# A change to a kernel

A Trainium2 kernel in raw Bass. Each change is traced through the code before it is run; then its result is given, and at the end why.

## The inputs

From the reference program:

~~~python
D_MODEL = 1024
BATCH = 1
SEQ = 256
DEPTH = 2
D_MIX = D_MODEL
CONV_CH = D_MIX // 4
CONV_WIDTH = 31
MLA_HEADS = 6
MLA_NOPE = 64
MLA_ROPE = 32
MLA_V = 64
MLA_Q_RANK = 256
MLA_KV_RANK = 128
DIFF_HEADS = 6
DIFF_HD = 32
DIFF_V = 2 * DIFF_HD
IN_COLS = 2 * CONV_CH + MLA_Q_RANK + MLA_KV_RANK + MLA_ROPE + 3 * DIFF_HEADS * DIFF_V
D_FF = 2816
N_EXPERTS = 8
TOP_K = 2
N_DENSE = (DEPTH + 1) // 2
N_MOE = DEPTH // 2
Q_BLOCK = 128
ROPE_THETA = 10000.0
RMS_EPS = 1e-6
LN_EPS = 1e-5
kernel_name = 'hybrid_conv_mla_diffattn_moe'
_drawn_inputs = setup_inputs
def setup_inputs(seed: int = 0) -> dict:
    key = jax.random.key(seed)
    ks = list(jax.random.split(key, 32))
    def nrm(shape, scale):
        return scale * jax.random.normal(ks.pop(), shape, jnp.float32)
    def gain(shape):
        return 1.0 + nrm(shape, 0.02)
    D, C, L = D_MODEL, CONV_CH, DEPTH
    return {
        'x': nrm((BATCH, SEQ, D), 1.0),
        'attn_norm': gain((L, D)),
        'w_in': nrm((L, D, IN_COLS), D ** -0.5),
        'b_glu': nrm((L, 2 * C), 0.02),
        'w_dw': nrm((L, CONV_WIDTH, C), CONV_WIDTH ** -0.5),
        'b_dw': nrm((L, C), 0.02),
        'conv_ln_g': gain((L, C)),
        'conv_ln_b': nrm((L, C), 0.02),
        'w_pw': nrm((L, C, C), C ** -0.5),
        'b_pw': nrm((L, C), 0.02),
        'q_norm': gain((L, MLA_Q_RANK)),
        'w_uq': nrm((L, MLA_Q_RANK, MLA_HEADS * (MLA_NOPE + MLA_ROPE)), MLA_Q_RANK ** -0.5),
        'kv_norm': gain((L, MLA_KV_RANK)),
        'w_ukv': nrm((L, MLA_KV_RANK, MLA_HEADS * (MLA_NOPE + MLA_V)), MLA_KV_RANK ** -0.5),
        'lambda_q1': nrm((L, DIFF_HD), 0.1),
        'lambda_k1': nrm((L, DIFF_HD), 0.1),
        'lambda_q2': nrm((L, DIFF_HD), 0.1),
        'lambda_k2': nrm((L, DIFF_HD), 0.1),
        'diff_subln': gain((L, DIFF_V)),
        'w_out': nrm((L, D_MIX, D), D_MIX ** -0.5),
        'ffn_norm': gain((L, D)),
        'w_gate_dense': nrm((N_DENSE, D, D_FF), D ** -0.5),
        'w_up_dense': nrm((N_DENSE, D, D_FF), D ** -0.5),
        'w_down_dense': nrm((N_DENSE, D_FF, D), D_FF ** -0.5),
        'w_router': nrm((N_MOE, D, N_EXPERTS), D ** -0.5),
        'w_gate_exp': nrm((N_MOE, N_EXPERTS, D, D_FF), D ** -0.5),
        'w_up_exp': nrm((N_MOE, N_EXPERTS, D, D_FF), D ** -0.5),
        'w_down_exp': nrm((N_MOE, N_EXPERTS, D_FF, D), D_FF ** -0.5),
        'final_norm': gain((D,)),
    }
def setup_inputs(seed=0):
    import zlib
    import numpy as np
    out = dict(_drawn_inputs(seed))
    spreads = {}
    factors = {'b_glu': 3.384,
     'conv_ln_g': 3.262,
     'conv_ln_b': 9.226,
     'q_norm': 8.0,
     'kv_norm': 7.732,
     'final_norm': 26.765,
     'b_pw': 6.217,
     'diff_subln': 4.838,
     'ffn_norm': 3.218}
    for name, (base, spread) in spreads.items():
        noise = np.random.default_rng([zlib.crc32(name.encode()), seed]).standard_normal(out[name].shape)
        drawn = base * np.exp(spread * noise) if base else spread * noise
        out[name] = __import__('jax').numpy.asarray(drawn.astype(out[name].dtype))
    for name, factor in factors.items():
        out[name] = (out[name] * factor).astype(out[name].dtype)
    return out
~~~

## The kernel

This version passes the check below. Parts that the changes do not touch are left out, as marked.

~~~python
import math
from contextlib import ExitStack
import numpy as np
import concourse.bass as bass
from concourse import mybir
ALU = mybir.AluOpType
ACT = mybir.ActivationFunctionType
AX = mybir.AxisListType
F32 = mybir.dt.float32
F32R = mybir.dt.float32r
I32 = mybir.dt.int32
U32 = mybir.dt.uint32
P = 128
D = 1024
T = 256
TT = T // P
KT = D // P
# ... lines 18 to 22 left out
HEADS = 6
# ... lines 24 to 27 left out
NE = 8
# ... lines 29 to 40 left out
FC = 256
NCH = FF // FC
NFF = 3 * NCH
PIECE = 2048
RAW_A, RAW_M, SPLIT = 4, 11, 3
NA = 2 * (NIN + NOUT) + NFF
ITEMS_MAX = NE + 3
LAYER_PIECE0 = [0, NIN + NOUT + NFF]
# ... lines 49 to 58 left out
CA = 5
CS_U = 5
CS_TAPS = CS_U - 1 + TAPS * 2
# ... lines 62 to 68 stand in the diff
SETUP_V = 5 + 2 * LAYERS + HEADS
def ff_order():
    order = [("G", 0), ("U", 0)]
    for c in range(1, NCH):
        order += [("G", c), ("U", c), ("D", c - 1)]
# ... lines 74 to 77 left out
K_ID = 0
K_U = K_ID + P
K_IOTA = K_U + P
# ... lines 81 to 109 left out
def build(nc, a, out):
    with ExitStack() as ctx:
        region = [ctx]
        def sb(name, shape, dt=F32):
            return region[0].enter_context(nc.sbuf_tensor(name, shape, dt))
        def sem(name):
            return ctx.enter_context(nc.semaphore(name))
        bank = [ctx.enter_context(nc.psum_tensor(f"bank{i}", [P, 512], F32)) for i in range(8)]
# ... lines 118 to 121 left out
        xn = sb("xn", [P, TT, D])
        hT_hi = sb("hT_hi", [P, KT, T], F32R)
        hT_lo = sb("hT_lo", [P, KT, T], F32R)
# ... lines 125 to 129 left out
        ms = sb("ms", [P, TT])
        rstd = sb("rstd", [P, TT])
        half_neg = sb("half_neg", [P, 2 * HEADS])
# ... lines 133 to 140 stand in the diff
        w_uq = sb("w_uq", [P, 2, HEADS * QD])
        w_ukv = sb("w_ukv", [P, HEADS * KVD])
        tabs = sb("tabs", [P, K_END2])
# ... lines 144 to 192 left out
        mixers.close()
        region[0] = ctx
        raw_m = sb("raw_m", [P, RAW_M - RAW_A, PIECE])
# ... lines 196 to 201 stand in the diff
        idf = sb("idf", [P, TT, NE])
        gap = sb("gap", [P, TT])
        e2 = sb("e2", [P, TT])
        w_top = sb("w_top", [P, 3, TT])
        oh = sb("oh", [P, 2, TT, NE])
        gw = sb("gw", [P, 2, TT, NE])
        chosen = sb("chosen", [P, TT, NE])
        less1 = sb("less1", [P, TT, NE])
        pos = sb("pos", [P, TT, NE])
        pos_m = sb("pos_m", [P, TT, NE])
        pos_hi = sb("pos_hi", [P, TT, NE])
        cnt = sb("cnt", [P, NE])
# ... lines 214 to 219 left out
        it_i = sb("it_i", [P, 4], I32)
        pos_item = sb("pos_item", [P, TT, ITEMS_MAX + 1])
        g_item = sb("g_item", [P, TT, ITEMS_MAX + 1])
        p_col = sb("p_col", [P, TT])
        g_col = sb("g_col", [P, TT])
        onehot = sb("onehot", [P, TT, P], F32R)
        onehot_t = sb("onehot_t", [P, TT, P], F32R)
# ... lines 227 to 230 left out
        sel_hi = hT_hi[:, 0:4, :].rearrange("p a b -> p (a b)").rearrange("p (k s) -> p k s", k=KT)
        sel_lo = hT_lo[:, 0:4, :].rearrange("p a b -> p (a b)").rearrange("p (k s) -> p k s", k=KT)
        y_hi = hT_hi[:, 4:8, :].rearrange("p a b -> p (a b)")
        y_lo = hT_lo[:, 4:8, :].rearrange("p a b -> p (a b)")
        ident = consts[:, K_ID:K_ID + P]
        upper = consts[:, K_U:K_U + P]
        iota = consts[:, K_IOTA:K_IOTA + P]
# ... lines 238 to 247 left out
        gfin_in = sem("gfin_in")
# ... lines 249 to 254 left out
        setup_v = sem("setup_v")
        setup_a = sem("setup_a")
# ... lines 257 to 260 left out
        hT_mm = sem("hT_mm")
        hThi_done = sem("hThi_done")
        hTlo_done = sem("hTlo_done")
# ... lines 264 to 285 left out
        x_upd = sem("x_upd")
# ... lines 287 to 291 left out
        route_mm = sem("route_mm")
        route_v = sem("route_v")
        route_a = sem("route_a")
# ... lines 295 to 309 stand in the diff
        trunk_uses = [len(range(s, NA, RAW_A)) if s < RAW_A else 0 for s in range(RAW_M)]
        def expert_slot(i, j):
            s = j % RAW_M
            tile = raw_a[:, s, :] if s < RAW_A else raw_m[:, s - RAW_A, :]
            return tile, raw_in[s], 16 * (trunk_uses[s] + j // RAW_M + 1) + i * (16 * NFF // RAW_M)
        def in_piece_view(t, p):
            c = IN_PIECES[p][1]
            return t[:, 0:KT * c].rearrange("p (k n) -> p k n", k=KT)
        def ff_src(wg, wu, wd, kind, c):
            if kind == "D":
                return wd[c * FC:(c + 1) * FC, :].rearrange("(k p) n -> p k n", p=P)
            w = wg if kind == "G" else wu
# ... lines 322 to 343 left out
        def _(sp):
# ... lines 345 to 379 left out
            def expert_loads(e, i, first):
                for j, (kind, c) in enumerate(ORDER):
# ... lines 382 to 389 left out
                    if kind == "D":
                        src = a["w_down_exp"][0][one, c * FC:(c + 1) * FC, :].rearrange("e (k p) n -> p (e k) n", p=P)
                    else:
                        w = a["w_gate_exp" if kind == "G" else "w_up_exp"][0]
                        src = w[one, :, c * FC:(c + 1) * FC].rearrange("e (k p) n -> p (e k) n", p=P)
# ... lines 395 to 399 left out
            n_items = sp.value_load(it_i[0:1, 0:1], min_val=NE, max_val=ITEMS_MAX)
# ... lines 401 to 406 left out
        def _(pool):
# ... lines 408 to 416 left out
            pool.dma_start(wr[:], a["w_router"][0].rearrange("(k p) e -> p k e", p=P)).then_inc(params_in, 16)
# ... lines 418 to 427 left out
            for l in range(LAYERS):
                norm_pow(2 * l)
                if l > 0:
                    pool.wait_ge(x_upd, 8)
                    nc.gpsimd.memset(u_pad[:], 0.0).then_inc(const_set, 1)
                pool.wait_ge(od_step, OD_STEPS * l + 5)
                nc.gpsimd.tensor_tensor(o_rstd[:].rearrange("p h t -> p (h t)"), o_ms[:].rearrange("p h t -> p (h t)"),
                                        half_neg[:], ALU.pow).then_inc(od_pow, 1)
                if l == LAYERS - 1:
# ... lines 437 to 442 stand in the diff
            norm_pow(2 * LAYERS)
        def hi_of(n):
            return hi_ring[:, n % SPLIT, :]
# ... lines 446 to 448 left out
        def _(act):
            A = nc.scalar.activation
            def split(n):
# ... lines 452 to 456 left out
                A(hi_of(n)[:, 0:w], t[:, 0:w], ACT.Copy).then_inc(hi_ready, 1)
            def split_expert(i, j):
                t, s, v = expert_slot(i, j)
                act.wait_ge(s, v)
                act.wait_ge(piece_used, NA + j - SPLIT + 1 + i * NFF)
                A(hi_of(NA + j), t, ACT.Copy).then_inc(hi_ready, 1)
            def norm_squares(j, upd=None):
                for t in range(TT):
                    if upd is None:
                        act.wait_ge(x_in[t], 16)
                    else:
                        act.wait_ge(x_upd, upd + 2 * t + 2)
                    A(xn[:, t, :], x[:, t, :], ACT.Square, accum_out=ss[:, t:t + 1]).then_inc(sumsq, 1)
            def norm_evac(j, g0):
                for k in range(KT):
                    if k % 2 == 0:
                        act.wait_ge(hT_mm, 4 * j + k // 2 + 1)
                    A(hT_hi[:, k, :], bank[k // 2][:, (k % 2) * T:(k % 2 + 1) * T], ACT.Copy,
# ... lines 475 to 480 left out
            A(vecs[:], bank[4][:, 0:V_END], ACT.Copy).then_inc(setup_a, 1)
            act.wait_ge(setup_a, 1)
            for l in range(LAYERS):
# ... lines 484 to 489 left out
                norm_evac(2 * l, V_ATTN + KT * l)
                split(n0 + 2)
                if l == 0:
                    act.wait_ge(setup_t, 2)
# ... lines 494 to 500 stand in the diff
                    ins.then_inc(mid_act, 1)
                for p in range(NIN):
# ... lines 503 to 509 left out
                    elif p == 1:
                        if l == 0:
                            act.wait_ge(setup_v, 1)
# ... lines 513 to 516 left out
                    elif p == 2:
                        A(cq[:], b[:].rearrange("p (c t) -> p c t", c=2), ACT.Copy)
# ... lines 519 to 597 left out
                for m, r3 in enumerate((2, 1, 0)):
                    act.wait_ge(yT_mm, 3 * l + m + 1)
                    A(hT_hi[:, 2 + 2 * r3:4 + 2 * r3, :], bank[r3][:].rearrange("p (c t) -> p c t", c=2),
                      ACT.Copy).then_inc(cat_hi, 1)
# ... lines 602 to 604 left out
                if l == 0:
# ... lines 606 to 609 left out
                    for j, (kind, c) in enumerate(ORDER):
                        if j + 2 < NFF:
                            split(f0 + j + 2)
                        if kind == "U":
                            act.wait_ge(piece_used, dense_done("U", c))
# ... lines 615 to 618 left out
                            for f in range(2):
                                act.wait_ge(prod_done, 2 * c + f + 1)
                                if c >= 2:
                                    act.wait_ge(piece_used, dense_done("D", c - 2))
# ... lines 623 to 654 stand in the diff
                    tc = transposed_after(kind, c)
                    if tc is not None:
                        act.wait_ge(act_t, tc + 1 + i * NCH)
                        if tc >= 2:
                            act.wait_ge(piece_used, expert_done(i, "D", tc - 2))
                        A(m_hi[:, tc % 2, :, :], bank[2 + tc % 2][:, 0:2 * P].rearrange("p (f s) -> p f s", f=2),
                          ACT.Copy).then_inc(act_hi, 1)
                gather_evac(i + 1)
# ... lines 663 to 668 stand in the diff
            act.dma_start(out.rearrange("b (t p) d -> p (b t) d", p=P)[:, 0, :], xn[:, 0, :]).then_inc(out_sent, 16)
            act.dma_start(out.rearrange("b (t p) d -> p (b t) d", p=P)[:, 1, :], xn[:, 1, :]).then_inc(out_sent, 16)
        @block.vector
        def _(dve):
            V = nc.vector
            def split(n):
                w = trunk_width.get(n, PIECE)
                dve.wait_ge(hi_ready, n + 1)
                V.tensor_tensor(lo_of(n)[:, 0:w], raw_slot(n)[0][:, 0:w], hi_of(n)[:, 0:w].bitcast(F32),
                                ALU.subtract).then_inc(lo_ready, 1)
            def split_expert(i, j):
                dve.wait_ge(hi_ready, NA + j + 1 + i * NFF)
                V.tensor_tensor(lo_of(NA + j), expert_slot(i, j)[0], hi_of(NA + j).bitcast(F32),
                                ALU.subtract).then_inc(lo_ready, 1)
            def norm_ms(j):
                for t in range(TT):
                    dve.wait_ge(sumsq, TT * j + t + 1)
                    V.tensor_scalar(ms[:, t:t + 1], ss[:, t:t + 1], 1.0 / D, RMS_EPS, ALU.mult, ALU.add
                                    ).then_inc(ms_ready, 1)
            def norm_rows(j):
                for t in range(TT):
                    dve.wait_ge(rstd_ready, TT * j + t + 1)
                    V.tensor_scalar(xn[:, t, :], x[:, t, :], rstd[:, t:t + 1], None, ALU.mult).then_inc(xn_ready, 1)
            def norm_evac(j, g0):
                for k in range(KT):
                    dve.wait_ge(hThi_done, KT * j + 2 * (k // 2) + 2)
                    V.scalar_tensor_tensor(hT_lo[:, k, :], bank[k // 2][:, (k % 2) * T:(k % 2 + 1) * T],
                                           vecs[:, g0 + k:g0 + k + 1], hT_hi[:, k, :].bitcast(F32),
                                           ALU.mult, ALU.subtract).then_inc(hTlo_done, 1)
            def add_to_x(done, a, banks):
                for q in range(4):
# ... lines 700 to 704 left out
                    V.tensor_tensor(x[:, t, n * 512:(n + 1) * 512], x[:, t, n * 512:(n + 1) * 512], banks[q][:],
                                    ALU.add).then_inc(x_upd, 1)
# ... lines 707 to 709 left out
            dve.wait_ge(setup_a, 1)
            V.tensor_scalar(neg_vecs[:], vecs[:], -1.0, None, ALU.mult).then_inc(setup_v, 1)
            for l in range(LAYERS):
# ... lines 713 to 719 left out
                norm_evac(2 * l, V_ATTN + KT * l)
                split(n0 + 2)
                def setup():
                    dve.wait_ge(params_in, 16 * N_PARAMS)
                    V.tensor_tensor(lam_prod[:], lam_in[:, 0:4:2], lam_in[:, 1:4:2], ALU.mult).then_inc(setup_v, 1)
                    dve.wait_ge(setup_v, 2)
                    V.tensor_reduce(lam_dot[:], lam_prod[:], AX.X, ALU.add).then_inc(setup_v, 1)
                    for h in range(HEADS):
# ... lines 728 to 734 stand in the diff
                def setup_lambda():
                    dve.wait_ge(setup_a, 4)
                    V.tensor_tensor(neg_lam[:], lam_exp[:, 1], lam_exp[:, 0], ALU.subtract).then_inc(setup_v, 1)
                    dve.wait_ge(setup_v, SETUP_V - LAYERS)
                    for m in range(LAYERS):
                        li = 0.8 - 0.6 * math.exp(-0.3 * m)
                        V.tensor_scalar(neg_lam[:, m:m + 1], neg_lam[:, m:m + 1], -li, None, ALU.add).then_inc(setup_v, 1)
# ... lines 742 to 818 left out
                def normalise(g):
# ... lines 820 to 829 left out
                    src = bank[5 + g % 2][:, 0:P * un].rearrange("p (u t d) -> p u t d", u=un, t=2)
# ... lines 831 to 837 left out
                    else:
                        h0 = u0 - 2 * HEADS
# ... lines 840 to 899 left out
                for m, r3 in enumerate((2, 1, 0)):
# ... lines 901 to 903 left out
                    V.tensor_tensor(hT_lo[:, 2 + 2 * r3:4 + 2 * r3, :], bank[r3][:].rearrange("p (c t) -> p c t", c=2),
                                    hT_hi[:, 2 + 2 * r3:4 + 2 * r3, :].bitcast(F32), ALU.subtract).then_inc(cat_lo, 1)
# ... lines 906 to 908 left out
                if l == 0:
# ... lines 910 to 913 left out
                    for j, (kind, c) in enumerate(ORDER):
                        if j + 2 < NFF:
                            split(f0 + j + 2)
                        if kind == "U":
                            for f in range(2):
# ... lines 919 to 921 left out
                                V.tensor_tensor(d_prod[:, c % 2, f, :], bank[(c % 2) * 2 + f][:, T:2 * T],
                                                d_sg[:, c % 2, f, :], ALU.mult).then_inc(prod_done, 1)
                            for f in range(2):
                                dve.wait_ge(act_hi, 2 * c + f + 1)
                                V.tensor_tensor(d_lo[:, c % 2, f, :], d_prod[:, c % 2, f, :],
                                                d_hi[:, c % 2, f, :].bitcast(F32), ALU.subtract).then_inc(act_lo, 1)
# ... lines 928 to 937 stand in the diff
                ins.then_inc(route_v, 1)
# ... lines 939 to 945 stand in the diff
            assert rv[0] == RV_GAP
            for t in range(TT):
                step(V.max_index(idx[:, t, :], m8[:, t, :], lg[:, t, :]), wait=t == TT - 1)
            step(V.tensor_copy(idf[:], idx[:]))
            for t in range(TT):
                for m in range(2):
# ... lines 952 to 959 stand in the diff
            step(V.tensor_tensor(w_top[:, 1, :], e2[:], w_top[:, 0, :], ALU.mult))
            for t in range(TT):
# ... lines 962 to 980 stand in the diff
                     wait=False)
            step(V.tensor_scalar(it_f[:, 0:1], incl[:, NE - 1:NE], float(NE), None, ALU.add))
            m = 0
            for j in range(3):
                for t in range(TT):
                    for src, dst in ((pos_hi, pos_item), (g_item, g_item)):
                        step(V.tensor_tensor_reduce(junk[:, m, :], sel[:, j, :], src[:, t, 0:NE], 1.0, 0.0, ALU.mult,
                                                    ALU.add, dst[:, t, NE + j:NE + j + 1]), wait=False)
                        m += 1
                step(V.tensor_tensor_reduce(junk[:, m, :], sel[:, j, :], iota[:, 0:NE], 1.0, 0.0, ALU.mult, ALU.add,
                                            it_f[:, 1 + j:2 + j]), wait=False)
# ... lines 992 to 1023 stand in the diff
                        if c >= 2:
# ... lines 1025 to 1030 stand in the diff
                        V.tensor_tensor(m_lo[:, tc % 2, :, :], bank[2 + tc % 2][:, 0:2 * P].rearrange("p (f s) -> p f s", f=2),
                                        m_hi[:, tc % 2, :, :].bitcast(F32), ALU.subtract).then_inc(act_lo, 1)
                    if kind == "U" and c == 5:
                        dve.wait_ge(onehot_tmm, i + 1)
                        dve.wait_ge(x_upd, XU0 + 4 * i)
                        V.tensor_copy(g_col[:], g_item[:, :, bass.ds(i, 1)].rearrange("p t o -> p (t o)")
                                      ).then_inc(route_v, 1)
# ... lines 1038 to 1056 stand in the diff
                dve.wait_ge(rstd_ready, 4 * TT + t + 1)
                V.scalar_tensor_tensor(xn[:, t, :], x[:, t, :], rstd[:, t:t + 1], g_bc[:], ALU.mult, ALU.mult
                                       ).then_inc(xn_ready, 1)
        @block.tensor
        def _(pe):
            M = nc.tensor.matmul
            def mm3(o, lh, ll, rh, rl, start, stop):
                M(o, lh, rh, start=start, stop=False)
                M(o, lh, rl, start=False, stop=False)
                return M(o, ll, rh, start=False, stop=stop)
            def norm_transposes(j):
                for t in range(TT):
                    pe.wait_ge(xn_ready, TT * j + t + 1)
                    for b in range(4):
                        for kk in range(2):
                            k = 2 * b + kk
                            r = nc.tensor.transpose(bank[b][:, kk * T + t * P:kk * T + (t + 1) * P],
                                                    xn[:, t, k * P:(k + 1) * P], ident)
                        if t == TT - 1:
                            r.then_inc(hT_mm, 1)
            pe.wait_ge(early_in, 16 * N_EARLY)
            pe.wait_ge(const_set, 5)
            for l in range(LAYERS):
                n0 = LAYER_PIECE0[l]
                norm_transposes(2 * l)
                if l == 0:
                    nc.tensor.transpose(bank[4][:, 0:V_END], vec_rows[:], ident[0:V_END, 0:V_END]).then_inc(setup_t, 1)
# ... lines 1084 to 1095 left out
                def project(p):
# ... lines 1097 to 1112 left out
                    else:
                        for t in range(TT):
                            for k in range(KT):
                                tok = slice(t * P, (t + 1) * P)
# ... lines 1117 to 1246 left out
                if l == 0:
                    f0 = n0 + NIN + NOUT
                    for j, (kind, c) in enumerate(ORDER):
# ... lines 1250 to 1252 left out
                        if kind == "D":
# ... lines 1254 to 1257 left out
                            for f, q in order:
                                t, nn = q // 2, q % 2
                                tok = slice(t * P, (t + 1) * P)
                                r = mm3(bank[4 + q][:], d_hi[:, c % 2, f, tok], d_lo[:, c % 2, f, tok],
# ... lines 1262 to 1266 left out
                        else:
                            if kind == "G" and c >= 2:
                                pe.wait_ge(prod_done, 2 * (c - 1))
                            for f in range(2):
                                o = bank[(c % 2) * 2 + f][:, 0:T] if kind == "G" else bank[(c % 2) * 2 + f][:, T:2 * T]
                                for k in range(KT):
                                    if j == 0 and f == 0:
                                        pe.wait_ge(hTlo_done, KT + max(k + 1, 2))
# ... lines 1275 to 1288 stand in the diff
            M(bank[5][:, NE:2 * NE], ones[:], chosen[:, 0, :], start=True, stop=False)
# ... lines 1290 to 1298 stand in the diff
                            for t in range(TT):
# ... lines 1300 to 1305 stand in the diff
                for f in range(2):
# ... lines 1307 to 1317 stand in the diff
                    if kind == "D":
                        if c == NCH - 1:
                            transpose_act(i, c)
                            pe.wait_ge(onehot_tdone, i + 1)
                            gather(i + 1)
                        pe.wait_ge(act_lo, GU0 + c + 1 + i * NCH)
                        for f in range(2):
                            for n in range(2):
                                r = mm3(bank[4 + n][:], m_hi[:, c % 2, f, :], m_lo[:, c % 2, f, :],
# ... lines 1327 to 1359 stand in the diff
def kernel(**inputs):
    import concourse.bacc as bacc
    from concourse.bass_utils import run_bass_kernel_spmd as run
# ... lines 1363 to 1365 left out
    a = {name: nc.dram_tensor(f"in_{name}", v.shape, F32, kind="ExternalInput").ap() for name, v in arrays.items()}
    out = nc.dram_tensor("out", (1, T, D), F32, kind="ExternalOutput").ap()
    build(nc, a, out)
    r = run(nc, [{f"in_{name}": v for name, v in arrays.items()}], core_ids=[0])
    return r.results[0]["out"]
~~~

## The check

Each version is built for the chip and then run in the instruction-level simulator with its race detector on. The run must end, and the outputs must be finite and agree with the reference within bounds. A version can fail by a data race, a semaphore race, a deadlock, NaN or inf, wrong values, a read of memory that it has not written, or a refusal by the build. The simulator fills memory that was never written with NaN and refuses most reads of bytes that still belong to an earlier tile.

## Change 1, to the kernel above

~~~diff
--- before.py
+++ after.py
@@ -62,7 +62,7 @@
 CS_CENTRED = CS_TAPS + 1
 CS_NORMED = CS_CENTRED + 1
 CS = CS_NORMED + 3
-RV_GAP, RV_CHOSEN = 4, 12
+RV_GAP, RV_CHOSEN = 5, 13
 GU0 = 2 * NCH
 XU0 = 12
 CR = 8
@@ -133,8 +133,7 @@
         eps_rms = sb("eps_rms", [P, 1])
         eps_ln = sb("eps_ln", [P, 1])
         wr = sb("wr", [P, KT, NE])
-        wr_hi = sb("wr_hi", [P, KT, NE], F32R)
-        wr_lo = sb("wr_lo", [P, KT, NE], F32R)
+        wr_parts = sb("wr_parts", [P, KT, 2, NE], F32R)
         mixers = ExitStack()
         region[0] = mixers
         w_pw = sb("w_pw", [P, 2, CONV])
@@ -196,6 +195,7 @@
         ht_hi = sb("ht_hi", [P, TT, D], F32R)
         ht_lo = sb("ht_lo", [P, TT, D], F32R)
         g_bc = sb("g_bc", [P, D])
+        lg_t = sb("lg_t", [2 * NE, T])
         lg = sb("lg", [P, TT, NE])
         m8 = sb("m8", [P, TT, NE])
         idx = sb("idx", [P, TT, NE], U32)
@@ -295,15 +295,17 @@
         items_ready = sem("items_ready")
         onehot_done = sem("onehot_done")
         gather_mm = sem("gather_mm")
-        gather_hi = sem("gather_hi")
-        gather_lo = sem("gather_lo")
+        gathered = sem("gathered")
         onehot_tmm = sem("onehot_tmm")
         onehot_tdone = sem("onehot_tdone")
         yhi_done = sem("yhi_done")
-        ylo_done = sem("ylo_done")
-        scat_mm = sem("scat_mm")
+        ylo_done = [sem(f"ylo_done{h}") for h in range(2)]
+        scat_mm = [sem(f"scat_mm{q}") for q in range(4)]
+        logits_mm = sem("logits_mm")
+        logits_out = sem("logits_out")
         h_rows = sem("h_rows")
         ht_split = sem("ht_split")
+        ht_lo_done = sem("ht_lo_done")
         block = ctx.enter_context(nc.Block())
         def raw_slot(n):
             return raw_a[:, n % RAW_A, :], raw_in[n % RAW_A], 16 * (n // RAW_A + 1)
@@ -437,6 +439,10 @@
                     pool.wait_ge(x_upd, 12)
                     pool.dma_start(g_bc[:], a["ffn_norm"][l:l + 1, :].broadcast_to([P, D])).then_inc(gfin_in, 16)
                 norm_pow(2 * l + 1)
+            pool.wait_ge(gfin_in, 16)
+            pool.wait_ge(hT_mm, 16)
+            for t in range(TT):
+                nc.gpsimd.tensor_tensor(xn[:, t, :], xn[:, t, :], g_bc[:], ALU.mult).then_inc(h_rows, 1)
             pool.wait_ge(h_rows, 2)
             pool.dma_start(g_bc[:], a["final_norm"].rearrange("(o d) -> o d", o=1).broadcast_to([P, D])
                            ).then_inc(gfin_in, 16)
@@ -494,7 +500,7 @@
                     A(dw[:], bank[7][:, 0:2 * LAYERS * TAPS].rearrange("p (c w) -> p c w", c=2),
                       ACT.Copy).then_inc(setup_a, 1)
                     act.wait_ge(params_in, 16 * N_PARAMS)
-                    A(wr_hi[:], wr[:], ACT.Copy).then_inc(setup_a, 1)
+                    A(wr_parts[:, :, 0, :], wr[:], ACT.Copy).then_inc(setup_a, 1)
                 def mid(g):
                     act.wait_ge(mid_mm, MID * l + g + 1)
                 def mid_inc(ins):
@@ -623,32 +629,33 @@
                                 A(d_hi[:, c % 2, f, :], d_prod[:, c % 2, f, :], ACT.Copy).then_inc(act_hi, 1)
                 else:
                     norm_evac(3, V_FFN + KT)
-            act.wait_ge(h_rows, 2)
-            A(ht_hi[:], xn[:], ACT.Copy).then_inc(ht_split, 1)
+            split_expert(0, 0)
+            act.wait_ge(logits_mm, 1)
+            A(lg_t[:], bank[4][0:2 * NE, 0:T], ACT.Copy).then_inc(logits_out, 1)
+            for t in range(TT):
+                act.wait_ge(h_rows, t + 1)
+                A(ht_hi[:, t, :], xn[:, t, :], ACT.Copy).then_inc(ht_split, 1)
             act.wait_ge(route_v, RV_GAP)
             A(e2[:], gap[:], ACT.Exp).then_inc(route_a, 1)
-            split_expert(0, 0)
             split_expert(0, 1)
             def gather_evac(i):
-                for h in range(2):
+                for h in range(4):
                     act.wait_ge(gather_mm, 4 * i + h + 1)
-                    A(sel_hi[:, 4 * h:4 * h + 4, :], bank[6 + h][:].rearrange("p (k s) -> p k s", k=4),
-                      ACT.Copy).then_inc(gather_hi, 1)
-            gather_evac(0)
-            act.wait_ge(items_ready, 1)
-            n_items = act.value_load(it_i[0:1, 0:1], min_val=NE, max_val=ITEMS_MAX)
-            with act.Fori(0, n_items) as i:
+                    part, b = (sel_hi, bank[6 + h]) if h < 2 else (sel_lo, bank[h - 2])
+                    h0 = 4 * (h % 2)
+                    A(part[:, h0:h0 + 4, :], b[:].rearrange("p (k s) -> p k s", k=4), ACT.Copy).then_inc(gathered, 1)
+            def item(i, more):
                 for j, (kind, c) in enumerate(ORDER):
-                    if j + 2 < NFF:
+                    if j + 2 < NFF or more is True:
                         split_expert(i, j + 2)
                     else:
-                        with act.If(i < n_items - 1):
+                        with act.If(more):
                             split_expert(i, j + 2)
                     if kind == "U":
                         act.wait_ge(piece_used, expert_done(i, "U", c))
                         act.wait_ge(prod_done, GU0 + c - 1 + i * NCH)
                         A(m_sg[:, c % 2, :], bank[c % 2][:, 0:FC], ACT.Silu).then_inc(sg_done, 1)
-                    if kind == "U" and c == 1:
+                    if kind == "G" and c == 2:
                         act.wait_ge(onehot_tmm, i + 1)
                         A(onehot_t[:], bank[6][:, 0:TT * P].rearrange("p (t s) -> p t s", t=TT),
                           ACT.Copy).then_inc(onehot_tdone, 1)
@@ -663,6 +670,12 @@
                 act.wait_ge(piece_used, expert_done(i, "D", NCH - 1))
                 for h in range(2):
                     A(y_hi[:, h * 512:(h + 1) * 512], bank[4 + h][:], ACT.Copy).then_inc(yhi_done, 1)
+            gather_evac(0)
+            item(0, True)
+            act.wait_ge(items_ready, 1)
+            n_items = act.value_load(it_i[0:1, 0:1], min_val=NE, max_val=ITEMS_MAX)
+            with act.Fori(1, n_items) as i:
+                item(i, i < n_items - 1)
             act.wait_ge(x_upd, XU0 + n_items * 4)
             norm_squares(4)
             act.wait_ge(xn_ready, 5 * TT)
@@ -728,7 +741,7 @@
                         slope = 2.0 ** (-8.0 * (h + 1) / HEADS)
                         V.scalar_tensor_tensor(bias[:, h, :], dist, -slope, mask, ALU.mult, ALU.add).then_inc(setup_v, 1)
                     dve.wait_ge(setup_a, 3)
-                    V.tensor_tensor(wr_lo[:], wr[:], wr_hi[:].bitcast(F32), ALU.subtract).then_inc(setup_v, 1)
+                    V.tensor_tensor(wr_parts[:, :, 1, :], wr[:], wr_parts[:, :, 0, :].bitcast(F32), ALU.subtract).then_inc(setup_v, 1)
                     for m in range(LAYERS):
                         li = 0.8 - 0.6 * math.exp(-0.3 * m)
                         V.tensor_scalar(subln[:, m], subln[:, m], 1.0 - li, None, ALU.mult).then_inc(setup_v, 1)
@@ -928,10 +941,11 @@
                     add_to_x(dense_done("D", NCH - 1), 1, bank[4:8])
                 else:
                     norm_evac(3, V_FFN + KT)
-            dve.wait_ge(gfin_in, 16)
-            dve.wait_ge(hT_mm, 16)
-            for t in range(TT):
-                V.tensor_tensor(xn[:, t, :], xn[:, t, :], g_bc[:], ALU.mult).then_inc(h_rows, 1)
+            def split_rows(t):
+                dve.wait_ge(ht_split, t + 1)
+                V.tensor_tensor(ht_lo[:, t, :], xn[:, t, :], ht_hi[:, t, :].bitcast(F32), ALU.subtract
+                                ).then_inc(ht_lo_done, 1)
+            split_expert(0, 0)
             rv = [0]
             def step(ins, wait=True):
                 rv[0] += 1
@@ -939,7 +953,9 @@
                 if wait:
                     dve.wait_ge(route_v, rv[0])
             dve.wait_ge(route_mm, 1)
-            step(V.tensor_copy(lg[:], bank[4][:, 0:TT * NE].rearrange("p (t e) -> p t e", t=TT)))
+            parts = bank[4][:, T:T + TT * 2 * NE].rearrange("p (t m e) -> p t m e", t=TT, m=2)
+            step(V.tensor_copy(lg[:], parts[:, :, 1]))
+            step(V.tensor_tensor(lg[:], lg[:], parts[:, :, 0], ALU.add))
             for t in range(TT):
                 step(V.max(m8[:, t, :], lg[:, t, :]), wait=t == TT - 1)
             step(V.tensor_tensor(gap[:], m8[:, :, 1], m8[:, :, 0], ALU.subtract), wait=False)
@@ -952,8 +968,26 @@
                     step(V.tensor_scalar(oh[:, m, t, :], iota[:, 0:NE], idf[:, t, m:m + 1], None, ALU.is_equal),
                          wait=False)
             dve.wait_ge(route_v, rv[0])
-            step(V.tensor_tensor(chosen[:], oh[:, 0], oh[:, 1], ALU.add), wait=False)
+            step(V.tensor_tensor(chosen[:], oh[:, 0], oh[:, 1], ALU.add))
             assert rv[0] == RV_CHOSEN
+            step(V.tensor_scalar(less1[:], chosen[:], -1.0, None, ALU.add), wait=False)
+            step(V.memset(pos_item[:], -1.0), wait=False)
+            step(V.memset(g_item[:], 0.0))
+            dve.wait_ge(route_mm, 2)
+            step(V.tensor_tensor(pos[:], bank[5][:, 0:TT * NE].rearrange("p (t e) -> p t e", t=TT), chosen[:],
+                                 ALU.mult))
+            step(V.tensor_tensor(pos_item[:, :, 0:NE], pos[:], less1[:], ALU.add))
+            def make_onehot(i):
+                V.tensor_copy(p_col[:], pos_item[:, :, bass.ds(i, 1)].rearrange("p t o -> p (t o)")
+                              ).then_inc(onehot_done, 1)
+                dve.wait_ge(onehot_done, 1 + i * 3)
+                for t in range(TT):
+                    V.tensor_scalar(onehot[:, t, :], iota, p_col[:, t:t + 1], None, ALU.is_equal
+                                    ).then_inc(onehot_done, 1)
+            make_onehot(0)
+            for t in range(TT):
+                split_rows(t)
+            split_expert(0, 1)
             dve.wait_ge(route_a, 1)
             step(V.tensor_scalar(w_top[:, 2, :], e2[:], 1.0, None, ALU.add))
             step(V.reciprocal(w_top[:, 0, :], w_top[:, 2, :]))
@@ -962,19 +996,11 @@
                 for m in range(2):
                     step(V.tensor_scalar(gw[:, m, t, :], oh[:, m, t, :], w_top[:, m, t:t + 1], None, ALU.mult),
                          wait=False)
-            step(V.tensor_scalar(less1[:], chosen[:], -1.0, None, ALU.add), wait=False)
-            step(V.memset(pos_item[:], -1.0), wait=False)
-            step(V.memset(g_item[:], 0.0))
+            step(V.tensor_copy(cnt[:], bank[5][:, TT * NE:3 * NE]))
             step(V.tensor_tensor(g_item[:, :, 0:NE], gw[:, 0], gw[:, 1], ALU.add), wait=False)
-            dve.wait_ge(route_mm, 2)
-            step(V.tensor_copy(pos[:], bank[5][:, 0:TT * NE].rearrange("p (t e) -> p t e", t=TT)), wait=False)
-            step(V.tensor_copy(cnt[:], bank[5][:, TT * NE:3 * NE]))
-            step(V.tensor_tensor(pos[:], pos[:], chosen[:], ALU.mult), wait=False)
             step(V.tensor_scalar(over[:], cnt[:], float(P), None, ALU.is_gt))
-            step(V.tensor_tensor(pos_m[:], pos[:], less1[:], ALU.add), wait=False)
             step(V.tensor_tensor_scan(incl[:], ones[:, 0:NE], over[:], 0.0, ALU.mult, ALU.add))
-            step(V.tensor_copy(pos_item[:, :, 0:NE], pos_m[:]), wait=False)
-            step(V.tensor_scalar(pos_hi[:], pos_m[:], -float(P), None, ALU.add), wait=False)
+            step(V.tensor_scalar(pos_hi[:], pos_item[:, :, 0:NE], -float(P), None, ALU.add), wait=False)
             step(V.tensor_tensor(rank[:], incl[:], over[:], ALU.subtract))
             for j in range(3):
                 step(V.scalar_tensor_tensor(sel[:, j, :], rank[:], float(j), over[:], ALU.is_equal, ALU.mult),
@@ -992,32 +1018,19 @@
                 m += 1
             dve.wait_ge(route_v, rv[0])
             V.tensor_copy(it_i[:], it_f[:]).then_inc(items_ready, 1)
-            def make_onehot(i):
-                V.tensor_copy(p_col[:], pos_item[:, :, bass.ds(i, 1)].rearrange("p t o -> p (t o)")
-                              ).then_inc(onehot_done, 1)
-                dve.wait_ge(onehot_done, 1 + i * 3)
-                for t in range(TT):
-                    V.tensor_scalar(onehot[:, t, :], iota, p_col[:, t:t + 1], None, ALU.is_equal
-                                    ).then_inc(onehot_done, 1)
-            def gather_evac(i):
-                for h in range(2):
-                    dve.wait_ge(gather_mm, 4 * i + 3 + h)
-                    V.tensor_copy(sel_lo[:, 4 * h:4 * h + 4, :], bank[h][:].rearrange("p (k s) -> p k s", k=4)
-                                  ).then_inc(gather_lo, 1)
-            make_onehot(0)
-            dve.wait_ge(ht_split, 1)
-            V.tensor_tensor(ht_lo[:], xn[:], ht_hi[:].bitcast(F32), ALU.subtract).then_inc(ht_split, 1)
-            split_expert(0, 0)
-            split_expert(0, 1)
-            gather_evac(0)
-            dve.wait_ge(items_ready, 1)
-            n_items = dve.value_load(it_i[0:1, 0:1], min_val=NE, max_val=ITEMS_MAX)
-            with dve.Fori(0, n_items) as i:
+            def scatter_add(items, q):
+                t, n = q // 2, q % 2
+                dve.wait_ge(scat_mm[q], items)
+                dve.wait_ge(x_upd, XU0 - 7 + q + 4 * items)
+                xs = x[:, t, n * 512:(n + 1) * 512]
+                V.scalar_tensor_tensor(xs, bank[6 + q % 2][:], g_col[:, t:t + 1], xs, ALU.mult, ALU.add
+                                       ).then_inc(x_upd, 1)
+            def item(i, more, first=False):
                 for j, (kind, c) in enumerate(ORDER):
-                    if j + 2 < NFF:
+                    if j + 2 < NFF or more is True:
                         split_expert(i, j + 2)
                     else:
-                        with dve.If(i < n_items - 1):
+                        with dve.If(more):
                             split_expert(i, j + 2)
                     if kind == "U":
                         dve.wait_ge(sg_done, GU0 + c + 1 + i * NCH)
@@ -1025,6 +1038,9 @@
                             dve.wait_ge(act_t, c - 1 + i * NCH)
                         V.tensor_tensor(m_prod[:, c % 2, :], bank[c % 2][:, FC:2 * FC], m_sg[:, c % 2, :],
                                         ALU.mult).then_inc(prod_done, 1)
+                    if not first and c <= 1 and kind == ("U", "G")[c]:
+                        scatter_add(i, 2 * c)
+                        scatter_add(i, 2 * c + 1)
                     tc = transposed_after(kind, c)
                     if tc is not None:
                         dve.wait_ge(act_hi, GU0 + tc + 1 + i * NCH)
@@ -1038,19 +1054,17 @@
                         dve.wait_ge(gather_mm, 4 + 4 * i)
                         dve.wait_ge(onehot_done, 3 + 3 * i)
                         make_onehot(i + 1)
-                gather_evac(i + 1)
+                        dve.wait_ge(route_v, rv[0] + 1 + i)
                 for h in range(2):
                     dve.wait_ge(yhi_done, 2 * i + 1 + h)
                     V.tensor_tensor(y_lo[:, h * 512:(h + 1) * 512], bank[4 + h][:],
-                                    y_hi[:, h * 512:(h + 1) * 512].bitcast(F32), ALU.subtract).then_inc(ylo_done, 1)
-                dve.wait_ge(route_v, rv[0] + 1 + i)
-                for q in range(4):
-                    t, n = q // 2, q % 2
-                    dve.wait_ge(scat_mm, 4 * i + q + 1)
-                    dve.wait_ge(x_upd, XU0 - 3 + q + 4 * i)
-                    xs = x[:, t, n * 512:(n + 1) * 512]
-                    V.scalar_tensor_tensor(xs, bank[6 + q % 2][:], g_col[:, t:t + 1], xs, ALU.mult, ALU.add
-                                           ).then_inc(x_upd, 1)
+                                    y_hi[:, h * 512:(h + 1) * 512].bitcast(F32), ALU.subtract).then_inc(ylo_done[h], 1)
+            item(0, True, first=True)
+            n_items = dve.value_load(it_i[0:1, 0:1], min_val=NE, max_val=ITEMS_MAX)
+            with dve.Fori(1, n_items) as i:
+                item(i, i < n_items - 1)
+            for q in range(4):
+                scatter_add(n_items, q)
             norm_ms(4)
             dve.wait_ge(gfin_in, 32)
             for t in range(TT):
@@ -1275,14 +1289,17 @@
                                     r = mm3(o, wh[:, k, f * P:(f + 1) * P], wl[:, k, f * P:(f + 1) * P],
                                             hT_hi[:, k, :], hT_lo[:, k, :], k == 0, k == KT - 1)
                             r.then_inc(piece_used, 1)
-            pe.wait_ge(hTlo_done, 4 * KT)
             pe.wait_ge(setup_v, SETUP_V)
+            for k in range(KT):
+                pe.wait_ge(hTlo_done, 3 * KT + k + 1)
+                w = wr_parts[:, k].rearrange("p m e -> p (m e)")
+                M(bank[4][0:2 * NE, 0:T], w, hT_hi[:, k, :], start=k == 0, stop=False)
+                r = M(bank[4][0:2 * NE, 0:T], w, hT_lo[:, k, :], start=False, stop=k == KT - 1)
+            r.then_inc(logits_mm, 1)
+            pe.wait_ge(logits_out, 1)
             for t in range(TT):
-                tok = slice(t * P, (t + 1) * P)
-                for k in range(KT):
-                    for m, (lh, rh) in enumerate([(hT_hi, wr_hi), (hT_hi, wr_lo), (hT_lo, wr_hi), (hT_lo, wr_lo)]):
-                        r = M(bank[4][:, t * NE:(t + 1) * NE], lh[:, k, tok], rh[:, k, :],
-                              start=k == 0 and m == 0, stop=k == KT - 1 and m == 3)
+                r = nc.tensor.transpose(bank[4][:, T + t * 2 * NE:T + (t + 1) * 2 * NE], lg_t[:, t * P:(t + 1) * P],
+                                        ident[0:2 * NE, 0:2 * NE])
             r.then_inc(route_mm, 1)
             pe.wait_ge(route_v, RV_CHOSEN)
             M(bank[5][:, 0:NE], upper, chosen[:, 0, :], start=True, stop=True)
@@ -1290,9 +1307,11 @@
             M(bank[5][:, NE:2 * NE], upper, chosen[:, 1, :], start=False, stop=True)
             M(bank[5][:, 2 * NE:3 * NE], ones[:], chosen[:, 0, :], start=True, stop=False)
             M(bank[5][:, 2 * NE:3 * NE], ones[:], chosen[:, 1, :], start=False, stop=True).then_inc(route_mm, 1)
-            def gather(i):
+            def gather(i, first=False):
                 pe.wait_ge(onehot_done, 3 + 3 * i)
-                for src, b0 in ((ht_hi, 6), (ht_lo, 0)):
+                for src, b0, parts_done in ((ht_hi, 6, ht_split), (ht_lo, 0, ht_lo_done)):
+                    if first:
+                        pe.wait_ge(parts_done, TT)
                     for h in range(2):
                         for kk in range(4):
                             k = 4 * h + kk
@@ -1300,6 +1319,16 @@
                                 r = M(bank[b0 + h][:, kk * P:(kk + 1) * P], src[:, t, k * P:(k + 1) * P],
                                       onehot[:, t, :], start=t == 0, stop=t == TT - 1)
                         r.then_inc(gather_mm, 1)
+            def scatter(items, q):
+                t, n = q // 2, q % 2
+                if q < 2:
+                    pe.wait_ge(ylo_done[n], items)
+                else:
+                    pe.wait_ge(x_upd, XU0 + q - 5 + 4 * items)
+                b = bank[6 + q % 2]
+                M(b[:], onehot_t[:, t, :], y_hi[:, n * 512:(n + 1) * 512], start=True, stop=False)
+                M(b[:], onehot_t[:, t, :], y_lo[:, n * 512:(n + 1) * 512], start=False, stop=True
+                  ).then_inc(scat_mm[q], 1)
             def transpose_act(i, c):
                 pe.wait_ge(prod_done, GU0 + c + 1 + i * NCH)
                 pe.wait_ge(act_lo, GU0 + c - 1 + i * NCH)
@@ -1307,11 +1336,7 @@
                     r = nc.tensor.transpose(bank[2 + c % 2][:, f * P:(f + 1) * P], m_prod[:, c % 2, f * P:(f + 1) * P],
                                             ident)
                 r.then_inc(act_t, 1)
-            pe.wait_ge(ht_split, 2)
-            gather(0)
-            pe.wait_ge(items_ready, 1)
-            n_items = pe.value_load(it_i[0:1, 0:1], min_val=NE, max_val=ITEMS_MAX)
-            with pe.Fori(0, n_items) as i:
+            def item(i, first=False):
                 for j, (kind, c) in enumerate(ORDER):
                     pe.wait_ge(lo_ready, NA + j + 1 + i * NFF)
                     wh, wl = ff_view(hi_of(NA + j), kind), ff_view(lo_of(NA + j), kind)
@@ -1327,33 +1352,32 @@
                                         wh[:, f, n * 512:(n + 1) * 512], wl[:, f, n * 512:(n + 1) * 512],
                                         c == 0 and f == 0, c == NCH - 1 and f == 1)
                     else:
-                        if kind == "G" and c == 0:
-                            pe.wait_ge(gather_hi, 2 + 2 * i)
-                            pe.wait_ge(gather_lo, 2 + 2 * i)
-                        elif kind == "G" and c >= 2:
+                        if kind == "G" and c >= 2:
                             pe.wait_ge(prod_done, GU0 + c - 1 + i * NCH)
                         o = bank[c % 2][:, 0:FC] if kind == "G" else bank[c % 2][:, FC:2 * FC]
                         for k in range(KT):
+                            if kind == "G" and c == 0 and k % 4 == 0:
+                                pe.wait_ge(gathered, 3 + k // 4 + 4 * i)
                             r = mm3(o, sel_hi[:, k, :], sel_lo[:, k, :], wh[:, k, :], wl[:, k, :], k == 0, k == KT - 1)
                     r.then_inc(piece_used, 1)
                     if kind == "G" and c >= 1:
                         transpose_act(i, c - 1)
-                    if kind == "U" and c == 1:
+                    if not first and c <= 1 and kind == ("U", "G")[c]:
+                        scatter(i, 2 * c)
+                        scatter(i, 2 * c + 1)
+                    if kind == "G" and c == 2:
                         pe.wait_ge(x_upd, XU0 + 4 * i)
                         for t in range(TT):
                             r = nc.tensor.transpose(bank[6][:, t * P:(t + 1) * P], onehot[:, t, :].bitcast(F32), ident)
                         r.then_inc(onehot_tmm, 1)
-                for q in range(4):
-                    t, n = q // 2, q % 2
-                    if q < 2:
-                        pe.wait_ge(gather_hi, 4 + 2 * i)
-                        pe.wait_ge(ylo_done, 2 * i + n + 1)
-                    else:
-                        pe.wait_ge(x_upd, XU0 + q - 1 + 4 * i)
-                    b = bank[6 + q % 2]
-                    M(b[:], onehot_t[:, t, :], y_hi[:, n * 512:(n + 1) * 512], start=True, stop=False)
-                    M(b[:], onehot_t[:, t, :], y_lo[:, n * 512:(n + 1) * 512], start=False, stop=True
-                      ).then_inc(scat_mm, 1)
+            gather(0, first=True)
+            item(0, first=True)
+            pe.wait_ge(items_ready, 1)
+            n_items = pe.value_load(it_i[0:1, 0:1], min_val=NE, max_val=ITEMS_MAX)
+            with pe.Fori(1, n_items) as i:
+                item(i)
+            for q in range(4):
+                scatter(n_items, q)
 _INS = ["x", "attn_norm", "w_in", "b_glu", "w_dw", "b_dw", "conv_ln_g", "conv_ln_b", "w_pw", "b_pw", "q_norm", "w_uq",
         "kv_norm", "w_ukv", "lambda_q1", "lambda_k1", "lambda_q2", "lambda_k2", "diff_subln", "w_out", "ffn_norm",
         "w_gate_dense", "w_up_dense", "w_down_dense", "w_router", "w_gate_exp", "w_up_exp", "w_down_exp", "final_norm"]
~~~

### Trace

1. The hunks in order.
 - RV_GAP 5, RV_CHOSEN 13.
 - `wr_parts` [P,KT,2,NE] replaces `wr_hi` and `wr_lo`.
 - New `lg_t` [16,256], 1 KiB per partition.
 - Semaphores: `gathered`, `ylo_done[2]`, `scat_mm[4]`, `logits_mm`, `logits_out`, `ht_lo_done`.
 - Pool now does `xn *= g_bc`.
 - ACT: `wr_parts` half 0; `split_expert(0, 0)` earlier; `lg_t` evacuation; per-t `ht_hi`; `gather_evac` over banks 6, 7, 0, 1; item 0 peeled; `onehot_t` moved to G2.
 - DVE: `wr_parts` half 1, reordered routing, deferred `scatter_add`, item 0 peeled.
 - PE: logits with the router as stationary operand in bank 4, transposes, deferred scatter, peeled item.

2. Routing counts. The `lg` copy is 1, the add 2, two `max` 3 and 4, `gap` 5, matching RV_GAP. Two `max_index` 6 and 7, `idf` 8, four `oh` 9 to 12, `chosen` 13, matching RV_CHOSEN and the assert.

3. Logits. The stationary operand is `wr_parts[:, k]`, 128 x 16, and the moving one is `hT_hi` or `hT_lo`, 128 x 256. The output is `bank[4][0:16, 0:256]`, 1 KiB of one bank. `start` is set only at k=0 on the hi half. Rows 0-7 hold wr hi, 8-15 wr lo; all four products are summed. Who fills the halves? ACT makes half 0 as the third `setup_a` increment, DVE waits 3 and makes half 1, and PE waits SETUP_V. PE waits `hTlo_done` 3*KT+k+1 per k; DVE itself waited for `hThi_done` there, so `hT_hi` is covered. Bank 4's earlier `add_to_x` reads precede `norm_evac(3)` on DVE.

4. Transposes. Input `lg_t[:, 128 columns]` is [16,128], identity 16x16, output [128,16] at columns 256 + 16t. PE waits `logits_out`, so ACT has left bank 4. DVE waits `route_mm` 1, copies m=1, waits, adds m=0; only one input is PSUM. `lg_t` lies in bytes of closed mixer temporaries, but ACT writes it after `logits_mm`, when layer 1's mixer reads lie behind the chain through x and `hTlo_done`. The extra 1 KiB is small, and the total cannot be formed from the printed lines.

5. Pool product. Is `xn` still being read by PE, or `g_bc` still unfilled? `gfin_in` 16 closes the load and `hT_mm` 16 (four per norm, four norms) closes the transposes, which waited `xn_ready`. Both operands are SBUF, legal for GpSimd. ACT waits `h_rows` t+1, DVE waits `ht_split` t+1, PE waits both parts at TT in `gather(0)`. The final-norm load into `g_bc` follows `h_rows` 2, so no reader is overtaken.

6. Start order for deadlock. ACT and DVE begin with piece 0; ACT's wait is `piece_used` NA-2, met by trunk pieces. The SP waits are left out, so nothing is built on them. ACT then needs `logits_mm`, which PE gives independently; `h_rows` comes from Pool; RV_GAP from DVE. DVE's `split_rows` needs ACT's two splits, made before ACT's RV_GAP wait. DVE's `split_expert(0, 1)` needs ACT after `e2`, whose only wait is already met. No cycle.

7. Reordered DVE dataflow. `chosen` is now waited before `less1`; steps 14 to 16 end in a wait before `pos`, and `pos` is waited before `pos_item`. `pos_item` equals pos*chosen + chosen - 1, as `pos_m` did. `gw` steps are covered by the wait after `cnt`, then `g_item` is summed, and later waits cover it before `tensor_tensor_reduce`. `pos_hi` is covered by the wait on `rank`. Reads of bank 5 follow `route_mm` 2.

8. Gathering. Item 0: `gather_mm` 1 to 4 gives banks 6, 7 to `sel_hi` and 0, 1 to `sel_lo`, `gathered` 1 to 4. G0 waits 3 at k=0: both hi halves, the first lo half, and bank 0 free. At k=4 it waits 4. G1 writes bank 1 later. Item 1: 7 and 8. The numbers fit.

9. Deferred scatter, item i=1. At U0 PE waits `ylo_done[0]` >= 1, `ylo_done[1]` >= 1; banks 6 and 7 were evacuated since G0 waited `gathered` 8. DVE waits `scat_mm[0]` 1 and `x_upd` 12-7+0+4 = 9, met by the trunk. After q=0, `x_upd` is 13; PE's q=2 waits 12+2-5+4 = 13, and q=3 waits 14. At i=2, q=0 waits 13, the previous update of the same slice. Can they block each other? PE's scatter at G1 follows `transpose_act(i, 0)`, which needs U0's product, done before DVE's first scatter. G1's weights were split at j=0. It runs through.

10. Operand lifetimes. `onehot_t` is rewritten by ACT at G2 after `onehot_tmm` i+1; PE issues those transposes after its G1 scatters and after `x_upd` 12+4i, so bank 6 is free too. ACT's order at G2 does not hold back PE's `transpose_act(i, 1)`, whose inputs come from U1. `g_col` is rewritten at U5 after all four adds, with `route_v` waited. `y_hi` is rewritten only after D10's `piece_used`, behind the G1 scatter on PE; matmuls complete in program order by the Trainium skill's TensorE page. D0's write to banks 4, 5 follows the U0 scatter's `ylo_done` waits.

11. Removed wait on the last scatter: `gather_hi` 4+2i is gone. Could bank 6 hold the unused gather n_items still being read? `ylo_done[0]` follows `yhi_done`, which ACT increments after `gather_evac(i + 1)`; the Trainium skill's PSUM page calls the ScalarE queue strict FIFO. The PE→ACT→DVE chain therefore covers banks 6 and 7.

12. Removed `items_ready` wait on DVE before `value_load`. Can DVE's sequencer read `it_i` early? Item 0 makes DVE wait `yhi_done`, which needs D10, which needs `act_lo` from DVE instructions queued after the `it_i` copy on an in-order engine; it also waits its own later `onehot_done` 4. The read comes well after.

13. Peeling. `more is True` splits j=33 and 34 as item 1's pieces; `n_items` >= 8, so item 1 exists, and 33 mod 11 = 0 and 33 mod 3 = 0 keep slots aligned. DVE raises `items_ready` before item 0, so loads may proceed. The loops run 1 to n_items, with `make_onehot(11)` at most, inside 12 columns. The epilogue adds item n_items - 1, and ACT's `x_upd` 12+4*n_items is reached.

14. Each new or renamed counter has one incrementing engine and monotone waits. The riskiest access is the last scatter into bank 6 without its direct evacuation wait; `pe.wait_ge(ylo_done[n], items)` closes it through `yhi_done`. No fault was found; the forecast is a pass, with residual doubt over unseen SP lines and the indirect orderings.

Verdict before the run: it passes the check (chance of passing: 84 in 100).

### Result

The version passed the check.

## Why change 1 passed

A near version failed with a data race:

~~~text
RaceCondition: Single-core race (core 0)
READ(chosen) without proper synchronization with prior op WRITE(chosen) which is DVE instruction #522, but this READ is only synchronized with DVE instructions through #521.
Prior Instruction I-3389 : DVE TensorTensor wait:S[route_v]>=12 out=[dt.float32@chosen_set:[[16, 128], [1, 16]]] in=[dt.float32@oh_set:[[32, 128], [1, 16]], dt.float32@oh_set+16:[[32, 128], [1, 16]]] op=AluOpType.add  update:S[route_v]++1
[cut]
~~~

From that version to this one (the hunks that bear on the fault; 8 others are left out):

~~~diff
--- before.py
+++ after.py
@@ -969,5 +969,5 @@
                          wait=False)
             dve.wait_ge(route_v, rv[0])
-            step(V.tensor_tensor(chosen[:], oh[:, 0], oh[:, 1], ALU.add), wait=False)
+            step(V.tensor_tensor(chosen[:], oh[:, 0], oh[:, 1], ALU.add))
             assert rv[0] == RV_CHOSEN
             step(V.tensor_scalar(less1[:], chosen[:], -1.0, None, ALU.add), wait=False)
~~~

The place where a near version broke is `chosen`, which the change now lets another DVE instruction read directly after it is written. In the kernel before the change, `less1` also read `chosen`, but only after waited steps such as the `w_top` ones had carried `route_v` past the write. The change moves the `less1` step directly after that write, so that protection is gone.

The line that keeps it right is `step(V.tensor_tensor(chosen[:], oh[:, 0], oh[:, 1], ALU.add))`, whose default `wait=True` issues `dve.wait_ge(route_v, rv[0])` at 13. The near version had `wait=False` there. Its message names the write of `chosen`, a DVE TensorTensor that waits `route_v` >= 12 and increments it, and a read synchronized only through the instruction before it. The shown part of the message does not print the reader; in the printed lines `less1` is the only DVE step that reads `chosen` before `route_v` is next waited for.

The rule comes from the message and from the Trainium skill's VectorE page: program order on that engine does not make a same-engine read-after-write safe; a semaphore wait does. The eight other hunks between the two versions are not printed, so what they change or prevent is not shown.

On a chip. No chip run of this version is shown, and a pass in the simulator leaves that open.

The trace in hindsight. The forecast was right. Step 7 decided it with "`chosen` is now waited before `less1`", though the last step ranked the final bank 6 scatter as riskiest. Step 2's count to 13 agrees with the near version's wait of 12 before the write. Recounted, the scatter waits also hold: at i=1, `scat_mm[0]` >= 1, `x_upd` 9 for q=0 and 13, 14 on PE for q=2, 3; at i=2, q=0 waits 13.

Step 14 is true of the printed lines but gives no test of why `ylo_done` and `scat_mm` became lists. The pass settles, for the simulator, the doubts about the removed `gather_hi` and `items_ready` waits. Steps 4, 6 and 13 leaned in part on left-out lines: the mixer reads, the space total and the SP loads.

To carry over. When a reordering of DVE steps puts a reader directly after its writer, check that the writer's own increment is waited for between them, because waits that stood between the two before the move no longer protect the read.
